# A change to a kernel

A Trainium2 kernel in raw Bass. Each change is traced through the code before it is run; then its result is given, and at the end why.

## The inputs

From the reference program:

~~~python
D_MODEL = 1024
BATCH = 1
SEQ = 256
DEPTH = 1
HEAD_DIM = 64
NSA_HEADS = 8
NSA_KV_GROUPS = 2
NSA_HPG = NSA_HEADS // NSA_KV_GROUPS
NSA_WIDTH = NSA_HEADS * HEAD_DIM
NSA_KV_WIDTH = NSA_KV_GROUPS * HEAD_DIM
CMP_LEN = 32
CMP_STRIDE = 16
CMP_HIDDEN = 2 * HEAD_DIM
SLC_BLOCK = 64
SLC_TOPN = 16
WINDOW = 512
MOBA_HEADS = 8
MOBA_WIDTH = MOBA_HEADS * HEAD_DIM
MOBA_BLOCK = 256
MOBA_TOPK = 3
TOTAL_HEADS = NSA_HEADS + MOBA_HEADS
Q_CHUNK = 32
RMS_EPS = 1e-6
COL_WIDTHS = (NSA_WIDTH, 6 * NSA_KV_WIDTH, 3 * NSA_HEADS, NSA_WIDTH, 3 * MOBA_WIDTH, MOBA_WIDTH, 2 * D_MODEL)
IN_COLS = NSA_WIDTH + 6 * NSA_KV_WIDTH + 3 * NSA_HEADS + NSA_WIDTH + 3 * MOBA_WIDTH + MOBA_WIDTH + 2 * D_MODEL
GRID_W = 64
CTX_LEN = 256
H_A = 8
KV_A = 2
G_A = H_A // KV_A
DH_A = 64
WINDOW_2 = 128
BLOCK = 128
BAND = BLOCK + 2 * WINDOW_2
H_B = 8
NOPE_B = 64
ROPE_B = 32
V_B = 64
Q_RANK = 384
KV_RANK = 256
MLA_SCALE = (NOPE_B + ROPE_B) ** -0.5
W_QA = H_A * DH_A
W_KA = KV_A * DH_A
def setup_inputs(seed=0):
    out = dict(first_inputs(seed))
    for name, value in second_inputs(seed + 1).items():
        if name != "x":
            out[name + "_2"] = value
    return out
def setup_inputs(seed=0):
    import zlib
    import numpy as np
    out = dict(_drawn_inputs(seed))
    spreads = {}
    factors = {'cmp_pe_k': 8.0,
     'ctx_2': 4.127,
     'b_mod_2': 8.0,
     'norm_attn_2': 8.0,
     'norm_ffn_2': 8.0,
     'sink_2': 8.0,
     'q_norm_2': 8.0,
     'kv_norm_2': 8.0,
     'w_q_up_2': 4.202}
    for name, (base, spread) in spreads.items():
        noise = np.random.default_rng([zlib.crc32(name.encode()), seed]).standard_normal(out[name].shape)
        drawn = base * np.exp(spread * noise) if base else spread * noise
        out[name] = __import__('jax').numpy.asarray(drawn.astype(out[name].dtype))
    for name, factor in factors.items():
        out[name] = (out[name] * factor).astype(out[name].dtype)
    return out
~~~

## The kernel

This version passes the check below. Parts that the changes do not touch are left out, as marked.

~~~python
from contextlib import ExitStack
import numpy as np
import concourse.bass as bass
from concourse import mybir
F32 = mybir.dt.float32
F32R = mybir.dt.float32r
ALU = mybir.AluOpType
ACT = mybir.ActivationFunctionType
AX_X = mybir.AxisListType.X
P = 128
S = 256
TOK = S // P
D = 1024
KC = D // P
HD = 64
EPS = 1e-6
FAR = 1e30
# ... lines 18 to 21 left out
CMPW = 16
# ... lines 23 to 30 left out
E = 16
CAP = 32
EG = 4
NG = E // EG
STREAM = (["W0", "W1", "W2", "W3", "W4", "M0", "WC", "W5", "M1", "W6", "M2", "W7", "M3", "W8", "M4", "W9", "M5",
           "WA", "M6", "W10", "M7", "W11", "M8", "WB", "M9", "C0", "WO0", "WO1", "C1", "M10", "KU0",
# ... lines 37 to 43 stand in the diff
EXPERT_CYCLE = [0, 1, 4, 5, 6, 7, 2, 3, 8]
def buffer_of(n):
    if n >= N_DENSE:
        i = n - N_DENSE
# ... lines 48 to 50 left out
HALVES = ([(name, h) for name in STREAM[N_DENSE + WHOLE:-4] for h in range(2)]
          + [(f"D{NG - 1}.{i}", h) for h in range(2) for i in range(4)])
# ... lines 53 to 57 left out
SPLIT_AFTER = {"hT01": "X2", "bG0": "X2", "bG1": "X2", "hT10": "X2"}
DENSE = ["xT00", "xT01", "xT10", "xT11", "qa0", "qa1", "kvc", "kvs", "va0", "va1", "qb0", "qb1",
         "kb0", "cH", "kb1", "cT", "vb0", "cK", "vb1", "cS", "za0", "za1", "cP", "zb0", "zb1",
         "cO0", "cO1", "gA00", "gA10", "yaT0", "gA01", "yaT1", "gA11", "modT0", "wa00", "ybT0",
         "wa10", "ybT1", "wa01", "wa11", "gB00", "gB10", "cxT00", "cxT01", "cxT10", "cxT11",
         "gB01", "gB11", "wb00", "ck0", "wb10", "mT00", "ck1", "mT10", "wb01", "wb11", "mT01",
         "modT1", "mT11", "wo00", "cc0", "cc1", "wo10", "clT", "wo01", "wo11", "ckv00", "ckv01",
         "ckv10", "hT00", "hT01", "ckv11", "bG0", "bG1", "hT10", "hT11",
# ... lines 66 to 80 stand in the diff
KEPT_AFTER = {"za1": 0, "wa11": 1, "kc2": 2}
LAST_USE = {"W0": "qa1", "W1": "kvs", "W2": "va1", "W3": "qb1", "W4": "kb1", "W5": "vb1", "W6": "za1", "W7": "zb1",
            "W8": "gA10", "W9": "gA11", "W10": "gB10", "W11": "gB11", "WA": "wa11", "WB": "wb11", "WC": "cH",
            "C0": "ck1", "C1": "cc1", "KU0": "ckv11", "WO0": "wo10", "WO1": "wo11", "X2": "xa12", "X1": "xa11",
            "X0": "xa10", "QU": "qu11", "KU1": "xkv11", "OUT0": "ou10", "OUT1": "ou11"}
# ... lines 86 to 90 left out
def schedule():
    out = []
    for name in DENSE:
# ... lines 94 to 111 left out
        if name == "xkv11":
            out += [("pair", 1), ("scale", 0), ("mask", 2), ("scale", 1)]
        if name == "qm1":
            out += [("mask", 3), ("soften", 2)]
        if name == "kx3":
            out += [("soften", 3), ("scale", 2)]
# ... lines 118 to 139 left out
def build(nc, A, out):
    ctx = ExitStack()
    with ctx:
        def sem(name):
            return ctx.enter_context(nc.semaphore(name))
        placed = {}
        def sb(name, cols):
            start = max((a + 4 * n for a, n in placed.values()), default=SBUF_START)
            assert start + 4 * cols <= SBUF_END
            placed[name] = (start, cols)
            return nc.alloc_sbuf_tensor_at(name, [P, cols], F32, offset=start)
        def parts_at(name, where, start, cols):
            return nc.alloc_sbuf_tensor_at(name, [P, cols], F32R, offset=placed[where][0] + 4 * start)
        ring = sb("ring", 2 * SLOT)
        parts = sb("parts", 2 * SLOT)
        x_sb = sb("x_sb", TOK * D)
        tz = sb("tz", 4096)
        turned = tz[:, 0:2048]
        zz = tz[:, 2048:4096]
        rows = sb("rows", TOK * D)
        tabs = sb("tabs", 4096)
        mo = sb("mo", 4096)
        qk = sb("qk", 5120)
        vvc = sb("vvc", 6656)
        modr = sb("modr", 1536)
        vv = vvc[:, 0:1536]
        vc = vvc[:, 1536:6656]
        sp = sb("sp", 1536)
        pt = sb("pt", 1536)
# ... lines 169 to 175 stand in the diff
            v = tensor[:, start:start + cols]
            return v.rearrange(pattern, **sizes) if pattern else v
# ... lines 178 to 184 stand in the diff
            if b < 2:
                return ring[:, b * SLOT:(b + 1) * SLOT]
            if b < 4:
                return parts[:, (b - 2) * SLOT:(b - 1) * SLOT]
# ... lines 189 to 230 left out
        xn = x_sb[:, :].rearrange("p (t d) -> p t d", t=TOK)
        rn = rows[:, :].rearrange("p (t d) -> p t d", t=TOK)
        uT = turned[:, :].rearrange("p (c s) -> p c s", c=KC)
        uhigh, xlow, mlow, hlow = (t_[:, :].rearrange("p (c s) -> p c s", c=KC)
# ... lines 235 to 295 left out
        oT = zz[:, :].rearrange("p (c s) -> p c s", c=KC)
# ... lines 297 to 299 left out
        bias = [view(tabs, 3072, 512), view(vc, 3584, 512), view(vc, 4096, 512)]
        pick = view(lat, 0, 512, "p (j q) -> p j q", j=4)
        nfin = gG
        xs = view(tz, 0, 1024, "p (c s) -> p c s", c=KC)
# ... lines 304 to 310 left out
        gcol = tiny(KC)
        nat = tiny(KC)
        nff = tiny(KC)
        nfc = tiny(KC)
        modc = tiny(96)
        mc = modc.rearrange("p (v q) -> p v q", v=2)
        qn = tiny(3)
        kvn = tiny(2)
        sink = tiny(8)
        iota = tiny(CAP)
        wr = tiny(KC * 32).rearrange("p (c e) -> p c e", c=KC)
        fold = tiny(E)
        cc = tiny(2 * KC)
        ccE = tiny(2 * KC)
        csil = tiny(KC * 32).rearrange("p (c v) -> p c v", c=KC)
        gates = tiny(48).rearrange("p (t i) -> p t i", t=TOK)
        ss = tiny(16)
        rs = tiny(16)
        half = tiny(4)
        mx = tiny(8).rearrange("p (u i) -> p u i", u=2)
        nm = tiny(8).rearrange("p (u i) -> p u i", u=2)
        sums = tiny(48).rearrange("p (u i) -> p u i", u=12)
        rc = tiny(48).rearrange("p (u i) -> p u i", u=12)
        cst = tiny(48).rearrange("p (i n) -> p i n", i=3)
        mx2 = tiny(32)
        nm2 = tiny(32)
        sm2 = tiny(32)
        sk2 = tiny(32)
        rc2 = tiny(32)
        scl = tiny(4 * KC).rearrange("p (i c) -> p i c", i=4)
# ... lines 341 to 346 stand in the diff
        msk = view(sp, 0, 256)
        cum = view(sp, 256, 256)
        zer = view(sp, 512, 256)
        partial = view(sp, 768, 256, "p (t s) -> p t s", t=TOK)
# ... lines 351 to 367 left out
        x_added = sem("x_added")
        spare_in = sem("spare_in")
# ... lines 370 to 379 left out
        const_in = sem("const_in")
# ... lines 381 to 395 left out
        squares = sem("squares")
        means = sem("means")
        roots = sem("roots")
        normed = sem("normed")
# ... lines 400 to 433 left out
        u_recip = sem("u_recip")
        u_norm_even = sem("u_norm_even")
        u_norm = sem("u_norm")
# ... lines 437 to 442 stand in the diff
        side_turn = sem("side_turn")
        side_a = sem("side_a")
        side_v = sem("side_v")
# ... lines 446 to 458 left out
        def D_(name):
            return DB[BANK_OF[name]]
        def filled(eng, name):
            eng.wait_ge(d_ready[BANK_OF[name]], USE_OF[name])
        def kept(eng, name):
            eng.wait_ge(d_free[BANK_OF[name]], USE_OF[name])
# ... lines 465 to 489 left out
        def leave(ins, name):
            ins.then_inc(d_free[BANK_OF[name]], 1)
        def bc(t, n):
            return t.rearrange("p (k n) -> p k n", n=1).to_broadcast([P, t.shape[1], n])
# ... lines 494 to 510 left out
        def unit_turned(eng, u, copy):
# ... lines 512 to 515 left out
            return copy(pT[u // 4 % 2][:, b, :, q * P:(q + 1) * P],
                        TB[u % 2][:, :].rearrange("p (i q) -> p i q", i=4))
        constants = ((w2k, "w2k"), (w2v, "w2v"), (cB, "cmp_bias"), (cM, "cmp_mask"), (view(vc, 4832, 32), "pe"),
                     (rope, "rope"), (nat, "norm_attn"), (nff, "norm_ffn"), (nfc, "norm_final"),
                     (qn, "q_norm"), (kvn, "kv_norm"), (iota, "iota"), (cc, "cond"),
                     (wr.rearrange("p c e -> p (c e)"), "w_router"))
        block = ctx.enter_context(nc.Block())
        @block.sync
        def _(eng):
            stream = A["stream"]
            for t in range(TOK):
                eng.dma_start(xn[:, t, :], A["x"][t * P:(t + 1) * P, :]).then_inc(x_in[t], 16)
            for n, name in enumerate(STREAM[:N_DENSE + WHOLE]):
# ... lines 529 to 543 left out
                elif b == 8:
                    filled(eng, "ou11")
                elif b == 9:
                    eng.wait_ge(x2_ready, 2 * TOK)
# ... lines 548 to 550 left out
                for piece in slot_pieces(name):
                    i, at = at, at + piece.shape[1]
                    if b == 9 and i:
                        filled(eng, "lg1")
# ... lines 555 to 558 left out
                if name == "W9":
                    kept(eng, "cO1")
                    eng.dma_start(cn, A["ctx"].rearrange("(t p) d -> p t d", p=P)).then_inc(ctx_in, 16)
                    eng.dma_start(post, A["norm_post"].to_broadcast([P, D])).then_inc(post_in, 16)
                    eng.dma_start(view(vc, 3584, 1024), A["mod_bias"][:, 512:1536]).then_inc(bias_in[1], 16)
            for k, (name, h) in enumerate(HALVES):
                n = STREAM.index(name)
                if k == 0:
                    eng.wait_ge(x_added, 1)
                else:
                    eng.wait_ge(h_used, k if k <= UNITS_IN_RING else 2 * WHOLE + k - UNITS_IN_RING + 1)
                w = SLOT // 4 if k == len(HALVES) - 1 else SLOT // 2
                eng.dma_start(half_columns(name, h, 0, w), stream[n, :, SLOT // 2 * h:SLOT // 2 * h + w])\
                   .then_inc(half_in(name, h)[0], 16)
            eng.dma_start(half_columns(name, h, w, 2 * w), stream[n, :, SLOT // 2 + w:]).then_inc(last_quarter, 16)
            for t in range(TOK):
                for h in range(2):
                    eng.wait_ge((y_first, y_ready)[h], t + 1)
                    eng.dma_start(out[t * P:(t + 1) * P, 512 * h:512 * h + 512], xn[:, t, 512 * h:512 * h + 512])\
# ... lines 578 to 580 left out
        def _(eng):
# ... lines 582 to 589 left out
            def copy(dst, src, name=None, scale=1.0):
                ins = act.activation(dst, src, ACT.Copy, scale=scale)
                if name:
                    leave(ins, name)
                return ins
            n_sq = [0]
            def sum_squares(src, k, junk):
                if n_sq[0]:
                    eng.wait_ge(squares, n_sq[0])
                act.activation(junk, src, ACT.Square, accum_out=ss[:, k:k + 1]).then_inc(squares, 1)
                n_sq[0] += 1
            for t in range(TOK):
                eng.wait_ge(x_in[t], 16)
                sum_squares(xn[:, t, :], t, pt[:, 0:D])
            def load_constants():
                for dst, name in constants:
                    eng.dma_start(dst, A[name]).then_inc(const_in, 16)
                eng.dma_start(sink, A["sink"].to_broadcast([P, 8])).then_inc(const_in, 16)
            def turned_mod(name, dst, add, mult):
                filled(eng, name)
                t = int(name[-2])
                for c in range(4):
                    k = 4 + c
                    ins = act.activation(dst[:, k, t * P:(t + 1) * P], D_(name)[:, c * P:(c + 1) * P], ACT.Identity,
                                         bias=add[:, k:k + 1], scale=mult[:, k:k + 1])
                leave(ins, name)
            def soften(u):
                eng.wait_ge(u_neg, u + 1)
                if u < 16:
                    act.activation(soft_at[u % 4], soft_at[u % 4], ACT.Exp, bias=nm2[:, u:u + 1],
                                   accum_out=sm2[:, u:u + 1]).then_inc(u_exp, 1)
                    j, b, _ = unit_of(u)
                    h = 4 * b + j
                    act.activation(sk2[:, u:u + 1], sink[:, h:h + 1], ACT.Exp, bias=nm2[:, u:u + 1]).then_inc(u_sink, 1)
                else:
                    eng.wait_ge(u_turn, u - 3)
                    act.activation(soft_at[u % 4], score_bank(u)[:, :], ACT.Exp, bias=nm2[:, u:u + 1], scale=MLA_SCALE,
                                   accum_out=sm2[:, u:u + 1]).then_inc(u_exp, 1)
            for kind, n in SCHEDULE:
                if kind == "split":
# ... lines 630 to 635 left out
                    copy(quarter(weight_parts, name, q), quarter(slot(name), name, q)).then_inc(split_a, 1)
                elif kind == "score":
                    u = n
                    eng.wait_ge(maxed, u + 1)
                    for b in range(2):
                        for q in range(TOK):
                            k = spn[:, u % 2, b, P * q:P + S * q]
                            ins = act.activation(k, k, ACT.Exp, bias=nm[:, u % 2, 2 * b + q:2 * b + q + 1],
                                                 accum_out=sums[:, u, 2 * b + q:2 * b + q + 1])
# ... lines 645 to 647 left out
                elif kind == "turn":
# ... lines 649 to 652 left out
                    copy(ptn[:, u % 2, 0, :], TB[0][:, 0:CAUSAL]).then_inc(turned_a, 1)
                elif kind == "dense":
                    name = n
                    if name in ("xT00", "xT01"):
# ... lines 657 to 660 left out
                        for c in range(4 * h, 4 * h + 4):
                            ins = act.activation(u32[:, c, 0:P], D_(name)[:, (c - 4 * h) * P:(c - 4 * h + 1) * P], ACT.Copy,
                                                 scale=gcol[:, c:c + 1])
                        leave(ins, name)
                    elif name == "xT11":
                        for h in range(2):
                            kept(eng, f"xT0{h}")
                            kept(eng, f"xT1{h}")
                            copy(uhigh[:, 4 * h:4 * h + 4, :], u32[:, 4 * h:4 * h + 4, :]).then_inc(high_ready, 1)
# ... lines 670 to 678 left out
                    elif name in ("va0", "va1"):
# ... lines 680 to 683 left out
                        if t == 1:
                            eng.wait_ge(const_in, 16 * (len(constants) + 1))
                            act.activation(ccE, cc, ACT.Tanh, scale=0.5).then_inc(cond_tanh, 1)
# ... lines 687 to 706 left out
                    elif name == "cT":
                        kept(eng, name)
                        act.activation(cE, cH, ACT.Tanh, scale=0.5).then_inc(c_act, 1)
                    elif name == "cS":
                        eng.wait_ge(c_vec, 2)
                        act.activation(cS, cS, ACT.Exp).then_inc(c_act, 1)
# ... lines 713 to 727 left out
                    elif name in ("hT01", "hT11"):
# ... lines 729 to 735 left out
                        copy(uhigh[:, 4:8, t * P:(t + 1) * P], hfull[:, 4:8, t * P:(t + 1) * P]).then_inc(high_ready, 1)
# ... lines 737 to 760 left out
                    elif name[:2] == "xa":
# ... lines 762 to 764 left out
                        copy(px[:, t, 512 * h:512 * h + w], D_(name)[:, 0:w], name)
# ... lines 766 to 770 left out
                    elif name in ("qwT0", "qwT1"):
                        filled(eng, name)
                        t = int(name[3])
                        copy(qwT[:, :, t * P:(t + 1) * P], D_(name)[:, :].rearrange("p (j s) -> p j s", j=4), name,
                             HD ** -0.5)
                    elif name[:2] == "qu":
# ... lines 777 to 779 left out
                        copy(qcat[:, t, :, :].rearrange("p h d -> p (h d)")[:, 480 * h:480 * h + w], D_(name)[:, 0:w], name)
                    elif name[:3] in ("ckv", "xkv"):
# ... lines 782 to 785 left out
                        copy(kcat[:, tk, 4 * h:4 * h + 4, 0:NOPE], src[:, :, 0:64])
                        leave(copy(vm[:, tk, 4 * h:4 * h + 4, :], src[:, :, 64:128]), name)
                        if name == "ckv11":
                            eng.wait_ge(x1_ready, 2)
                            sum_squares(xn[:, 1, :], 9, sp[:, 0:D])
                    elif name[:2] in ("qm", "kx", "kc") and int(name[2]) % 2 == 0:
                        filled(eng, name)
                        copy(mla_turned(name), D_(name)[0:QK, :].rearrange("p (h s) -> p h s", h=2), name)
            def finished(p):
                eng.wait_ge(u_pv, p + 1)
                copy(oT[:, p, :], OB[p % 2][:, 0:S]).then_inc(u_out, 1)
            for s in range(2, 17):
                if s == 2:
                    for u in range(2):
                        unit_turned(eng, u, copy).then_inc(u_turned_a, 1)
# ... lines 801 to 805 left out
                for u in (2 * s - 2, 2 * s - 1):
                    if not vector_turns(u):
                        unit_turned(eng, u, copy).then_inc(u_turned_a, 1)
            finished(7)
            def chosen(src, g):
                for c in range(4):
                    ins = act.activation(xs[:, c, :], src[:, c * P:(c + 1) * P], ACT.Identity,
                                         bias=mc[:, 0, 24 + c:25 + c], scale=scl[:, 2, c:c + 1])
# ... lines 814 to 821 stand in the diff
                    if name == "ou11":
# ... lines 823 to 832 stand in the diff
                    leave(act.activation(xs[:, c, :], D_(name)[:, 0:P], ACT.Identity,
                                         bias=mc[:, 0, 24 + c:25 + c], scale=scl[:, 2, c:c + 1]), name)
            for g in range(NG):
                experts_done(eng, "G", g)
                if g:
                    eng.wait_ge(e_h, g)
                act.activation(hE, bank[0][:, :], ACT.Tanh, scale=0.5).then_inc(e_tanh, 1)
                if g == 0:
                    eng.wait_ge(side_turn, 1)
                    copy(ohT[:, 0:2, :], bank[2][:, :].rearrange("p (g s) -> p g s", g=2)).then_inc(side_a, 1)
# ... lines 843 to 846 left out
                copy(hT, bank[0][:, :], scale=0.5).then_inc(e_hT, 1)
                if g < 2:
                    eng.wait_ge(gate_turn, g + 1)
                    copy((gF, nfin)[g][:, 0:512], bank[0][:, :]).then_inc(gate_a, 1)
# ... lines 851 to 853 left out
            for t in range(TOK):
                eng.wait_ge(times_norm, t + 1)
                eng.wait_ge(roots, 13 + t)
                act.activation(xn[:, t, 0:512], xn[:, t, 0:512], ACT.Copy, scale=rs[:, 4 + t:5 + t]).then_inc(y_first, 1)
        @block.gpsimd
        def _(eng):
# ... lines 860 to 869 left out
            for n, (k, w) in enumerate([(0, 1), (1, 1), (2, 2), (6, 2), (4, 1), (8, 1), (5, 1), (9, 1), (10, 2), (12, 2),
                                        (14, 1), (15, 1), (4, 1), (5, 1)]):
                if n == 10:
                    for u in range(16):
                        eng.wait_ge(u_exp, u + 1)
                        eng.wait_ge(u_sink, u + 1)
                        pool.tensor_tensor(sm2[:, u:u + 1], sm2[:, u:u + 1], sk2[:, u:u + 1], ALU.add).then_inc(u_summed, 1)
# ... lines 877 to 882 left out
                eng.wait_ge(means, n + 1)
                pool.tensor_tensor(rs[:, k:k + w], ss[:, k:k + w], half[:, 2:3].to_broadcast([P, w]), ALU.pow)\
                    .then_inc(roots, 1)
# ... lines 886 to 900 left out
        def _(eng):
            pe_ = nc.tensor
            def begin(name):
                if USE_OF[name] >= 2:
                    eng.wait_ge(d_free[BANK_OF[name]], USE_OF[name] - 1)
                return D_(name)
            def turn(dst, src, n=P, m=P):
                return pe_.transpose(dst, src, ident[0:n, 0:n])
            def turn_tiles(name, src, cols=P):
                o = begin(name)
                for c in range(4):
                    ins = turn(o[:, c * P:(c + 1) * P], src[:, c * P:(c + 1) * P])
                ins.then_inc(d_ready[BANK_OF[name]], 1)
# ... lines 914 to 944 left out
            def done(ins, name):
                ins.then_inc(d_ready[BANK_OF[name]], 1)
# ... lines 947 to 959 left out
            def dense(name):
                if name[:2] == "xT":
# ... lines 962 to 965 left out
                    eng.wait_ge(normed, t + 1)
# ... lines 967 to 1057 left out
                elif name[:3] == "cxT":
                    t, h = int(name[3]), int(name[4])
                    eng.wait_ge(normed, 3 + t)
# ... lines 1061 to 1108 left out
                elif name[:2] == "hT":
                    t, h = int(name[2]), int(name[3])
                    eng.wait_ge(normed, 5 + t)
# ... lines 1112 to 1206 left out
            for kind, n in SCHEDULE:
# ... lines 1208 to 1240 left out
                elif kind == "pv":
# ... lines 1242 to 1254 left out
                    for b in range(2):
# ... lines 1256 to 1258 left out
                        pe_.matmul(o[:, 0:64], pr[:, 0:P], v[:, 0, c:c + HD], start=True, stop=True)
                        pe_.matmul(o[:, 64:128], pr[:, P:2 * P], v[:, 0, c:c + HD], start=True, stop=False)
                        ins = pe_.matmul(o[:, 64:128], pr[:, 2 * P:3 * P], v[:, 1, c:c + HD], start=False, stop=True)
                    ins.then_inc(pvs, 1)
            def latent_scores(s):
# ... lines 1264 to 1267 left out
                for u in (2 * s, 2 * s + 1):
                    h, q = (u - 16) // 2, u % 2
                    pe_.matmul(score_bank(u)[:, :], qmT[0:QK, h, q * P:(q + 1) * P], kmT[0:QK, h, :], start=True, stop=True)\
# ... lines 1271 to 1283 left out
            def pair_pv(p, tiles):
                if 0 in tiles:
                    turned_out(eng, 4 * p + 2)
                    turned_out(eng, 4 * p + 3)
# ... lines 1288 to 1294 stand in the diff
                            v = (pc[:, i, P + HD * b:P + HD * (b + 1)] if i < 2 else
                                 xv[:, (i - 2) * P + HD * b:(i - 2) * P + HD * (b + 1)])
                        else:
                            v = vm[:, i, 2 * (p - 4) + b, :]
                        ins = pe_.matmul(OB[p % 2][HD * b:HD * b + HD, 0:S], v, pT[p % 2][:, b, i, :], start=(i == 0),
# ... lines 1300 to 1320 stand in the diff
                    begin(name)
# ... lines 1322 to 1339 stand in the diff
                    eng.wait_ge(aff_ready, 2)
                    begin(name)
                    for t in range(TOK):
                        ins = turn(D_(name)[0:E, t * P:(t + 1) * P], aff[:, t, :])
                    done(ins, name)
                elif name == "slT":
                    for x in ("rT01", "rT10", "rT11", "lg1"):
                        kept(eng, x)
                    eng.wait_ge(x2_ready, 2 * TOK)
                    for t in range(TOK):
                        for h in range(2):
                            ins = pe_.matmul(bank[4 + 2 * t + h][:, :], ident[:, :], xn[:, t, 512 * h:512 * h + 512],
# ... lines 1352 to 1355 left out
                    eng.wait_ge(slots_ready, 1)
                    begin(name)
                    for t in range(TOK):
                        ins = turn(D_(name)[:, t * E:(t + 1) * E], cum[0:E, t * P:(t + 1) * P], E)
# ... lines 1360 to 1365 stand in the diff
            def gather(o, g, chunks):
                for i, c in enumerate(chunks):
                    for t in range(TOK):
                        ins = pe_.matmul(o[:, i * P:(i + 1) * P], rn[:, t, c * P:(c + 1) * P], oh[:, t, g * P:(g + 1) * P],
                                         start=(t == 0), stop=(t == TOK - 1))
                return ins
            def first_output(h, first, last):
                name = f"ou0{h}"
                if first == 0:
                    arrived(eng, f"OUT{h}")
                    eng.wait_ge(u_exp, 30)
                    begin(name)
                w = weights(f"OUT{h}", KC, 512)
                for c in range(first, last):
                    eng.wait_ge(u_out, c + 1)
                    ins = pe_.matmul(D_(name)[:, :], oT[:, c, 0:P], w[:, c, :], start=(c == 0), stop=(c == KC - 1))
                if last == KC:
# ... lines 1383 to 1388 stand in the diff
                    if ahead < 8:
                        window_scores(ahead)
                    elif ahead < 16:
# ... lines 1392 to 1402 left out
            first_output(0, 6, KC)
            first_output(1, 6, KC)
            for name in TAIL[:-4]:
                tail(name)
                unread(WARM.get(name, 0), bank[3])
            def scattered(g, t, h, a=0, w=512):
                return pe_.matmul(bank[4 + 2 * t + h][:, a:a + w], ohT[:, g, t * P:(t + 1) * P],
                                  yE[:, 512 * h + a:512 * h + a + w], start=False,
                                  stop=(g == NG - 1 and a + w == 512))
            def second_products(where, e, i, h, a, w):
                name = f"D{NG - 1}.{i}"
                c = 512 * e + a if (h, name) != (1, STREAM[-1]) else 1024 * (a // 256) + 256 * e
                return pe_.matmul(where[32 * e:32 * e + 32, a:a + w], hT[:, i * P + 32 * e:i * P + 32 * e + 32],
                                  half_columns(name, h, c, c + w), start=(i == 0), stop=(i == 3),
                                  tile_position=(0, 32 * e))
            for g in range(NG):
                for m, b in (("G", 0), ("U", 1)):
                    if g == 0:
                        kept(eng, ("afT", "gx7")[b])
# ... lines 1422 to 1425 left out
                    for i in range(4):
# ... lines 1427 to 1433 left out
                        for k in range(2):
                            half_arrived(eng, f"{m}{g}.{i}", k)
                            c = 2 * i + k
                            for e in range(EG):
                                ins = pe_.matmul(bank[b][32 * e:32 * e + 32, :], xs[:, c, e * CAP:(e + 1) * CAP], w[e][k],
# ... lines 1439 to 1488 left out
            for i in range(4):
                half_arrived(eng, f"D{g}.{i}", 0)
# ... lines 1491 to 1495 left out
            for i in range(4):
                half_arrived(eng, f"D{g}.{i}", 1)
# ... lines 1498 to 1517 left out
        def _(eng):
            dve = nc.vector
            steps = [0]
            n_mean = [0]
# ... lines 1522 to 1525 left out
            def mean_root(k, w, width, n_squares):
                eng.wait_ge(squares, n_squares)
                dve.tensor_scalar(ss[:, k:k + w], ss[:, k:k + w], 1.0 / width, EPS, ALU.mult, ALU.add).then_inc(means, 1)
                n_mean[0] += 1
                eng.wait_ge(roots, n_mean[0])
# ... lines 1531 to 1542 stand in the diff
                for c in range(4):
                    k = 4 * h + c
                    o, i = dst[:, k, t * P:(t + 1) * P], D_(name)[:, c * P:(c + 1) * P]
                    if add is None:
                        ins = dve.tensor_scalar(o, i, mult[:, k:k + 1], None, ALU.mult)
                    else:
                        ins = dve.tensor_scalar(o, i, mult[:, k:k + 1], add[:, k:k + 1], ALU.mult, ALU.add)
                leave(ins, name)
            def normalise(t, k, n_squares, dst=rn):
                mean_root(k + t, 1, D, n_squares)
                dve.tensor_scalar(dst[:, t, :], xn[:, t, :], rs[:, k + t:k + t + 1], None, ALU.mult).then_inc(normed, 1)
            def block1_norm(t):
                mean_root(4 + t, 1, D, 5 + 2 * t)
                eng.wait_ge(post_in, 16)
                own(dve.scalar_tensor_tensor(rn[:, t, :], rn[:, t, :], rs[:, 4 + t:5 + t], post, ALU.mult, ALU.mult))
                dve.tensor_tensor(xn[:, t, :], xn[:, t, :], rn[:, t, :], ALU.add).then_inc(x1_ready, 1)
                eng.wait_ge(x1_ready, t + 1)
            def rotate(x, t, heads, n, at):
# ... lines 1561 to 1568 left out
                for f in range(2):
                    ins = dve.tensor_tensor(b5[:, :, :, f, :], x5[:, :, :, 1 - f, :],
                                            s4[:, :, :, f, :].to_broadcast([P, heads, 2, n]), ALU.mult)
                own(ins)
                return dve.tensor_tensor(x, a, b, ALU.add)
# ... lines 1574 to 1577 left out
            def late_x(t):
# ... lines 1579 to 1584 left out
                eng.wait_ge(squares, i)
                dve.tensor_scalar(ss[:, i:i + 1], ss[:, i:i + 1], 1.0 / QR, EPS, ALU.mult, ALU.add)
                dve.tensor_scalar(ss[:, i + 1:i + 2], ss[:, i + 1:i + 2], 1.0 / KVR, EPS, ALU.mult, ALU.add)\
                   .then_inc(means, 1)
                n_mean[0] += 1
                eng.wait_ge(roots, n_mean[0])
                dve.tensor_scalar(px[:, t, CQ:CQ + QR], px[:, t, CQ:CQ + QR], rs[:, i:i + 1], None, ALU.mult)
                dve.tensor_scalar(px[:, t, CKV:CKV + KVR], px[:, t, CKV:CKV + KVR], rs[:, i + 1:i + 2], None, ALU.mult)\
# ... lines 1593 to 1677 left out
            for kind, n in SCHEDULE:
# ... lines 1679 to 1699 left out
                elif kind == "mod kept":
                    eng.wait_ge(mod_used, 4 * n + 4)
                    eng.wait_ge(bias_in[min(n, 1)], 16)
                    dve.tensor_tensor(mod[:, n, :], MB[:, :], bias[n], ALU.add).then_inc(mod_kept, 1)
# ... lines 1704 to 1710 left out
                elif kind == "context":
# ... lines 1712 to 1716 left out
                    for t in range(TOK):
                        dve.tensor_scalar(cn[:, t, :], cn[:, t, :], rs[:, 2 + t:3 + t], None, ALU.mult)\
                           .then_inc(normed, 1)
                elif kind == "dense":
# ... lines 1721 to 1749 left out
                    elif name == "va1":
# ... lines 1751 to 1753 left out
                        eng.wait_ge(const_in, 16 * (len(constants) + 1))
# ... lines 1755 to 1799 left out
                    elif name == "cS":
# ... lines 1801 to 1805 left out
                        dve.tensor_tensor(s3, s3, bc(cst[:, 0, :], CMPW), ALU.subtract).then_inc(c_vec, 1)
# ... lines 1807 to 1834 left out
                    elif name[:2] == "wb":
# ... lines 1836 to 1842 left out
                        dve.tensor_tensor(m, m, e, ALU.add).then_inc(m_ready, 1)
# ... lines 1844 to 1864 left out
                    elif name == "clT":
# ... lines 1866 to 1868 left out
                        leave(ins, name)
# ... lines 1870 to 1878 left out
                    elif name[:2] == "hT":
                        t, h = int(name[2]), int(name[3])
                        c, q = slice(4 * h, 4 * h + 4), slice(t * P, (t + 1) * P)
                        if h == 0:
                            turned_mod(name, hfull, mc[:, 0, 0:8], scl[:, 0, :])
# ... lines 1884 to 1896 left out
                    elif name == "kwT":
                        filled(eng, name)
                        leave(dve.tensor_copy(kwin, D_(name)[:, :]), name)
                        dve.tensor_copy(xv.rearrange("p (t d) -> p t d", t=TOK), px[:, :, VA:VA + P])
                    elif name[:2] in ("lq", "lk"):
# ... lines 1902 to 1904 left out
                        leave(dve.tensor_tensor(dst[:, :, t * P:(t + 1) * P],
                                                D_(name)[:, 0:n_ * P].rearrange("p (c s) -> p c s", c=n_), bc(w, P),
# ... lines 1907 to 1910 left out
                        rope_q(int(name[2]))
                    elif name[:2] in ("qm", "kx", "kc") and int(name[2]) % 2 == 1:
                        filled(eng, name)
# ... lines 1914 to 1919 stand in the diff
                        unit_neg(u)
                        if 3 <= u - 2 < 16:
                            unit_scale(u - 2)
# ... lines 1923 to 1929 left out
            def chosen(src, g):
                for i in range(4):
                    c = 4 + i
# ... lines 1933 to 1946 stand in the diff
            for i in range(2, 4):
                own(dve.tensor_tensor(fold, fold, ident[:, 32 * i:32 * i + E], ALU.add))
            for name in TAIL:
                if name == "ou11":
                    partial_logits(0)
                    softened(0)
                if name[:2] == "ou":
# ... lines 1954 to 1956 left out
                    filled(eng, name)
                    r = rn[:, t, 512 * h:512 * h + 512]
                    x = xn[:, t, 512 * h:512 * h + 512]
# ... lines 1960 to 1973 stand in the diff
                    softened(1)
                elif name == "afT":
                    dve.memset(zer[0:E], 0.0)
                    filled(eng, name)
                    leave(dve.tensor_copy(affT[0:E], D_(name)[0:E, 0:S]), name)
                    kept(eng, name)
                    cur = affT
                    for i in range(CAP // 8):
                        dve.max(top8[0:E], cur[0:E]).then_inc(top_found, 1)
                        eng.wait_ge(top_found, i + 1)
                        nxt = work if cur is affT else affT
                        own(dve.match_replace(nxt[0:E], top8[0:E], cur[0:E], -1.0))
                        cur = nxt
                    own(dve.tensor_scalar(msk[0:E], cur[0:E], 0.0, None, ALU.is_lt))
                    own(dve.tensor_tensor_scan(cum[0:E], msk[0:E], zer[0:E], 0.0, ALU.add, ALU.add))
                    dve.tensor_tensor(cum[0:E], cum[0:E], msk[0:E], ALU.mult).then_inc(slots_ready, 1)
                elif name == "slT":
                    filled(eng, name)
                    leave(dve.tensor_copy(slt, D_(name)[:, 0:2 * E].rearrange("p (t e) -> p t e", t=TOK)), name)
                    kept(eng, name)
                    for lo, n_ in ((0, EG), (EG, E - EG)):
                        for t in range(TOK):
                            ins = dve.tensor_tensor(oh[:, t, lo * CAP:(lo + n_) * CAP].rearrange("p (e s) -> p e s", e=n_),
                                                    bc(slt[:, t, lo:lo + n_], CAP), over(iota, n_), ALU.is_equal)
                        ins.then_inc(oh_ready, 1)
                elif name[:2] == "gx" and int(name[2]) % 2 == 0:
                    filled(eng, name)
                    c = int(name[2])
                    leave(dve.tensor_scalar(xs[:, c, :], D_(name)[:, 0:P], scl[:, 2, c:c + 1], mc[:, 0, 24 + c:25 + c],
                                            ALU.mult, ALU.add), name)
                elif name == "gx7":
                    eng.wait_ge(oh_ready, 2)
                    for t in range(TOK):
                        ins = dve.tensor_tensor(ohv[:, t, :].rearrange("p (e s) -> p e s", e=E),
                                                oh[:, t, :].rearrange("p (e s) -> p e s", e=E), bc(aff[:, t, :], CAP), ALU.mult)
                    ins.then_inc(oh_ready, 1)
            for g in range(NG):
                eng.wait_ge(e_tanh, g + 1)
                own(dve.scalar_tensor_tensor(hA, hE, 1.0, bank[0][:, :], ALU.add, ALU.mult))
# ... lines 2013 to 2035 left out
            def final_mean(t):
                eng.wait_ge(squares, 19 + t)
                dve.scalar_tensor_tensor(ss[:, 4 + t:5 + t], ss[:, 4 + t:5 + t], 1.0 / D, ss[:, t:t + 1],
                                         ALU.mult, ALU.add).then_inc(means, 1)
            for t in range(TOK):
                first_half(t, 17 + t)
                dve.tensor_tensor(xn[:, t, 0:512], bank[4 + 2 * t][:, :], nfin[:, 0:512], ALU.mult).then_inc(times_norm, 1)
# ... lines 2043 to 2049 left out
            for t in range(TOK):
                eng.wait_ge(roots, n_mean[0] + t + 1)
                dve.scalar_tensor_tensor(xn[:, t, 512:1024], bank[5 + 2 * t][:, :], rs[:, 4 + t:5 + t], nfin[:, 512:1024],
                                         ALU.mult, ALU.mult).then_inc(y_ready, 1)
def shape_tables():
# ... lines 2055 to 2067 left out
    bias = np.full((P, 2, 4, 2, CMPW), -FAR, np.float32)
# ... lines 2069 to 2167 left out
~~~

## The check

Each version is built for the chip and then run in the instruction-level simulator with its race detector on. The run must end, and the outputs must be finite and agree with the reference within bounds. A version can fail by a data race, a semaphore race, a deadlock, NaN or inf, wrong values, a read of memory that it has not written, or a refusal by the build. The simulator fills memory that was never written with NaN and refuses most reads of bytes that still belong to an earlier tile.

## Change 1, to the kernel above

~~~diff
--- before.py
+++ after.py
@@ -37,7 +37,7 @@
            "X2", "M11", "X1", "X0", "QU", "KU1", "OUT0", "OUT1"]
           + [f"{m}{g}.{i}" for g in range(NG) for m in ("G", "U", "D") for i in range(4)])
 N_DENSE = STREAM.index("G0.0")
-WARM = {"ou11": 28, "rT11": 10, "ls1": 8}
+WARM = {"ou11": 8, "rT11": 5, "ls1": 10, "lg1": 2}
 BUFFERS = 10
 SECOND = STREAM.index("WA")
 LATE = {"WO0": 1, "WO1": 4, "C1": 0, "M10": 1, "KU0": 0, "X2": 1, "M11": 5, "X1": 0, "X0": 1, "QU": 0, "KU1": 1, "OUT0": 2, "OUT1": 3}
@@ -66,15 +66,15 @@
          "kc0", "kc1", "kc3", "xa02", "kc2", "xa12", "modT2", "xa01", "xa11", "xa00", "lq0",
          "xa10", "lq1", "lk0", "lk1", "qu00", "qu01", "xkv00", "xkv01", "qwT0", "qu10", "qwT1", "kwT",
          "qu11", "xkv10", "xkv11", "qm0", "qm1", "qm2", "qm3", "kx0", "kx1", "kx2", "kx3"]
-TAIL = ["ou00", "ou01", "ou10", "rT00", "rT01", "ou11", "rT10", "rT11", "lg1", "ls1", "afT", "slT", "gx0", "gx1", "gx2", "gx3",
+TAIL = ["ou00", "ou01", "ou10", "rT00", "rT01", "rT10", "ou11", "rT11", "lg1", "ls1", "afT", "slT", "gx0", "gx1", "gx2", "gx3",
         "gx4", "gx5", "gx6", "gx7"]
 ROUTER = {"xT10": 2, "xT11": 3, "cxT00": 2, "cxT01": 3, "cxT10": 4, "cxT11": 5, "mT01": 2, "modT1": 3, "mT11": 4,
           "hT00": 6, "hT01": 5, "modT2": 2, "lq0": 2, "lq1": 3, "lk0": 2, "lk1": 3, "afT": 0, "slT": 1,
-          "rT00": 2, "rT01": 3, "rT10": 4, "rT11": 5, "lg0": 6, "ls0": 7, "hT10": 2, "hT11": 3, "kc0": 4, "kc1": 5, "qm0": 4, "qm1": 5, "kx0": 6, "kx1": 7, "lg1": 6, "ls1": 7,
+          "rT00": 2, "rT01": 3, "rT10": 4, "rT11": 5, "lgb": 7, "lg0": 6, "ls0": 7, "hT10": 2, "hT11": 3, "kc0": 4, "kc1": 5, "qm0": 4, "qm1": 5, "kx0": 6, "kx1": 7, "lg1": 6, "ls1": 7,
           **{f"gx{c}": (2, 7, 1)[c % 3] for c in range(KC)}}
 GROUPS = [name for name in DENSE + TAIL if name not in ROUTER]
 BANK_OF = {name: n % 2 for n, name in enumerate(GROUPS)} | ROUTER
-ORDER = DENSE + ["lg0", "ls0"] + TAIL
+ORDER = DENSE + ["lgb", "lg0", "ls0"] + TAIL
 USE_OF = {name: sum(BANK_OF[m] == BANK_OF[name] for m in ORDER[:n + 1]) for n, name in enumerate(ORDER)}
 MOD_AFTER = {"qb1": 0, "cT": 1, "za0": 2, "za1": 3, "cO1": 4, "gA11": 5, "wa10": 6, "wa11": 7,
              "gB10": 8, "gB11": 9, "clT": 10, "bG1": 11}
@@ -169,7 +169,7 @@
         lat = sb("lat", 2176)
         ident = sb("ident", P)
         rope = lat[:, 1792:2176]
-        small = sb("small", 1400)
+        small = sb("small", 1460)
         late_slot = nc.alloc_sbuf_tensor_at("late_slot", [P, 3072], F32, offset=placed["vvc"][0] + 4 * SLOT)
         used = {}
         def view(tensor, start, cols, pattern=None, **sizes):
@@ -178,7 +178,7 @@
         def tiny(cols):
             a = used.get("small", 0)
             used["small"] = a + cols
-            assert a + cols <= 1400
+            assert a + cols <= 1460
             return small[:, a:a + cols]
         def slot(name):
             b = BUFFER[STREAM.index(name)]
@@ -341,6 +341,8 @@
         aff = tiny(32).rearrange("p (t e) -> p t e", t=TOK)
         slt = tiny(32).rearrange("p (t e) -> p t e", t=TOK)
         rst = tiny(8)
+        logit = tiny(2 * E).rearrange("p (t e) -> p t e", t=TOK)
+        shift = tiny(E)
         affT = view(pt, 1024, 256)
         work = view(pt, 1280, 256)
         top8 = tiny(8)
@@ -437,6 +439,8 @@
         x2_ready = sem("x2_ready")
         logit_max = sem("logit_max")
         aff_ready = sem("aff_ready")
+        exp_done = sem("exp_done")
+        wr_scaled = sem("wr_scaled")
         top_found = sem("top_found")
         slots_ready = sem("slots_ready")
         oh_ready = sem("oh_ready")
@@ -814,8 +818,13 @@
                 return ins
             def soft(t):
                 eng.wait_ge(logit_max, t + 1)
-                leave(act.activation(aff[:, t, :], D_(f"ls{t}")[:, 0:E], ACT.Exp, bias=rst[:, t:t + 1],
-                                     accum_out=rst[:, 2 + t:3 + t]), f"ls{t}")
+                act.activation(aff[:, t, :], logit[:, t, :], ACT.Exp, bias=rst[:, t:t + 1],
+                               accum_out=rst[:, 2 + t:3 + t]).then_inc(exp_done, 1)
+            def normed_rows(t):
+                eng.wait_ge(roots, 11 + t)
+                for h in range(2):
+                    cols = slice(512 * h, 512 * h + 512)
+                    act.activation(rn[:, t, cols], xn[:, t, cols], ACT.Copy, scale=rs[:, 14 + t:15 + t]).then_inc(normed, 1)
             for name in TAIL:
                 if name[:2] == "ou":
                     t, h = int(name[2]), int(name[3])
@@ -823,10 +832,15 @@
                         soft(0)
                     eng.wait_ge(x2_ready, 2 * t + h + 1)
                     sum_squares(xn[:, t, 512 * h:512 * h + 512], 14 + t if h else t, sp[:, 0:512])
-                elif name in ("rT01", "rT11"):
-                    turned_mod(name, uT, mc[:, 0, 24:32], scl[:, 2, :])
+                elif name in ("rT01", "rT10"):
+                    filled(eng, name)
+                    t, h = int(name[2]), int(name[3])
+                    copy(uT[:, 4 * h:4 * h + 4, t * P:(t + 1) * P], D_(name)[:, :].rearrange("p (c s) -> p c s", c=4), name)
+                    if name == "rT01":
+                        normed_rows(0)
                 elif name == "ls1":
                     soft(1)
+                    normed_rows(1)
                 elif name[:2] == "gx" and int(name[2]) % 2:
                     filled(eng, name)
                     c = int(name[2])
@@ -1288,7 +1302,7 @@
                     if p >= 2:
                         eng.wait_ge(u_out, p - 1)
                     else:
-                        kept(eng, f"kx{p}")
+                        kept(eng, ("kx0", "lgb")[p])
                 for i in tiles:
                     for b in range(2):
                         if p < 4:
@@ -1300,21 +1314,28 @@
                                          stop=(i == 3), tile_position=(0, HD * b))
                 if 3 in tiles:
                     ins.then_inc(u_pv, 1)
-            def logits(t):
+            def logits(t, h):
                 name = f"lg{t}"
-                for h in range(2):
-                    kept(eng, f"rT{t}{h}")
-                begin(name)
-                for c in range(KC):
+                if (t, h) == (0, 0):
+                    eng.wait_ge(wr_scaled, 1)
+                kept(eng, f"rT{t}{h}")
+                if h == 0:
+                    begin(name)
+                for c in range(4 * h, 4 * h + 4):
                     a = 32 * (c % 4)
                     ins = pe_.matmul(D_(name)[a:a + 32, 0:P], wr[:, c, :], uT[:, c, t * P:(t + 1) * P], start=(c < 4),
                                      stop=(c >= 4), tile_position=(0, a))
-                done(ins, name)
+                if h == 1:
+                    done(ins, name)
             def logit_sums(t):
                 name = f"ls{t}"
                 kept(eng, f"lg{t}")
                 begin(name)
                 done(pe_.matmul(D_(name)[:, 0:E], partial[:, t, :], fold, start=True, stop=True), name)
+            def turned_rows(name):
+                t, h = int(name[2]), int(name[3])
+                eng.wait_ge(x2_ready, 2 * t + h + 1)
+                turn_tiles(name, xn[:, t, 512 * h:512 * h + 512])
             def tail(name):
                 if name[:3] == "ou1":
                     t, h = int(name[2]), int(name[3])
@@ -1322,18 +1343,22 @@
                     w = weights(f"OUT{h}", KC, 512)
                     for c in range(KC):
                         if name == "ou11" and c == 4:
-                            logits(0)
+                            logits(0, 0)
+                            logits(0, 1)
+                        if name == "ou11" and c == 5:
+                            turned_rows("rT10")
                         if name == "ou11" and c == 6:
                             logit_sums(0)
                         ins = pe_.matmul(D_(name)[:, :], oT[:, c, t * P:(t + 1) * P], w[:, c, :], start=(c == 0),
                                          stop=(c == KC - 1))
                     done(ins, name)
                 elif name[:2] == "rT":
-                    t, h = int(name[2]), int(name[3])
-                    eng.wait_ge(normed, 7 + 2 * t + h)
-                    turn_tiles(name, rn[:, t, 512 * h:512 * h + 512])
+                    if name == "rT11":
+                        logits(1, 0)
+                    if name != "rT10":
+                        turned_rows(name)
                 elif name == "lg1":
-                    logits(1)
+                    logits(1, 1)
                 elif name == "ls1":
                     logit_sums(1)
                 elif name == "afT":
@@ -1360,6 +1385,7 @@
                     done(ins, name)
                 elif name[:2] == "gx":
                     if name == "gx0":
+                        eng.wait_ge(normed, 10)
                         eng.wait_ge(oh_ready, 1)
                     begin(name)
                     done(gather(D_(name), 0, [int(name[2])]), name)
@@ -1383,6 +1409,13 @@
                     done(ins, name)
             for s in range(2, 17):
                 if s == 2:
+                    kept(eng, "modT1")
+                    eng.wait_ge(const_in, 16 * (len(constants) + 1))
+                    begin("lgb")
+                    for c in range(KC):
+                        ins = pe_.matmul(D_("lgb")[:, 0:E], mc[:, 0, 24 + c:25 + c].to_broadcast([P, P]), wr[:, c, 0:E],
+                                         start=(c == 0), stop=(c == KC - 1))
+                    done(ins, "lgb")
                     unit_turn(0)
                     unit_turn(1)
                 for ahead in (2, 3) if s == 2 else (s + 1,):
@@ -1531,12 +1564,6 @@
             def first_half(k, n_squares):
                 eng.wait_ge(squares, n_squares)
                 own(dve.tensor_scalar(ss[:, k:k + 1], ss[:, k:k + 1], 1.0 / D, EPS, ALU.mult, ALU.add))
-            def half_root(k, k_first, n_squares):
-                eng.wait_ge(squares, n_squares)
-                dve.scalar_tensor_tensor(ss[:, k:k + 1], ss[:, k:k + 1], 1.0 / D, ss[:, k_first:k_first + 1],
-                                         ALU.mult, ALU.add).then_inc(means, 1)
-                n_mean[0] += 1
-                eng.wait_ge(roots, n_mean[0])
             def turned_mod(name, dst, add, mult):
                 filled(eng, name)
                 t, h = int(name[-2]), int(name[-1])
@@ -1914,6 +1941,10 @@
                         leave(dve.tensor_copy(mla_turned(name), D_(name)[0:QK, :].rearrange("p (h s) -> p h s", h=2)),
                               name)
             for s in range(2, 17):
+                if s == 3:
+                    filled(eng, "lgb")
+                    leave(dve.tensor_copy(shift, D_("lgb")[:, 0:E]), "lgb")
+                    dve.tensor_tensor(wr, wr, bc(scl[:, 2, :], 32), ALU.mult).then_inc(wr_scaled, 1)
                 if s < 16:
                     for u in (2 * s, 2 * s + 1):
                         unit_max(u)
@@ -1933,14 +1964,23 @@
                     ins = dve.tensor_scalar(xs[:, c, :], src[:, i * P:(i + 1) * P], scl[:, 2, c:c + 1],
                                             mc[:, 0, 24 + c:25 + c], ALU.mult, ALU.add)
                 return ins
+            def half_mean(t):
+                eng.wait_ge(squares, 14 + 2 * t)
+                dve.scalar_tensor_tensor(ss[:, 14 + t:15 + t], ss[:, 14 + t:15 + t], 1.0 / D, ss[:, t:t + 1],
+                                         ALU.mult, ALU.add).then_inc(means, 1)
+                n_mean[0] += 1
             def partial_logits(t):
                 filled(eng, f"lg{t}")
                 leave(dve.tensor_copy(partial[:, t, :], D_(f"lg{t}")[:, 0:P]), f"lg{t}")
             def softened(t):
                 name = f"ls{t}"
                 filled(eng, name)
-                dve.tensor_reduce(rst[:, t:t + 1], D_(name)[:, 0:E], AX_X, ALU.max, negate=True).then_inc(logit_max, 1)
+                eng.wait_ge(roots, 11 + t)
+                leave(dve.scalar_tensor_tensor(logit[:, t, :], D_(name)[:, 0:E], rs[:, 14 + t:15 + t], shift, ALU.mult, ALU.add),
+                      name)
                 kept(eng, name)
+                dve.tensor_reduce(rst[:, t:t + 1], logit[:, t, :], AX_X, ALU.max, negate=True).then_inc(logit_max, 1)
+                eng.wait_ge(exp_done, t + 1)
                 own(dve.reciprocal(rst[:, 4 + t:5 + t], rst[:, 2 + t:3 + t]))
                 dve.tensor_scalar(aff[:, t, :], aff[:, t, :], rst[:, 4 + t:5 + t], None, ALU.mult).then_inc(aff_ready, 1)
             own(dve.tensor_tensor(fold, ident[:, 0:E], ident[:, 32:32 + E], ALU.add))
@@ -1960,14 +2000,15 @@
                     leave(dve.tensor_tensor(r, D_(name)[:, :], gG[:, 512 * h:512 * h + 512], ALU.mult), name)
                     kept(eng, name)
                     dve.tensor_tensor(x, x, r, ALU.add).then_inc(x2_ready, 1)
-                    if h == 1:
-                        half_root(14 + t, t, 14 + 2 * t)
-                        for w in range(2):
-                            cols = slice(512 * w, 512 * w + 512)
-                            dve.tensor_scalar(rn[:, t, cols], xn[:, t, cols], rs[:, 14 + t:15 + t], None, ALU.mult)\
-                               .then_inc(normed, 1)
-                elif name in ("rT00", "rT10"):
-                    turned_mod(name, uT, mc[:, 0, 24:32], scl[:, 2, :])
+                    if name == "ou01":
+                        half_mean(0)
+                elif name in ("rT00", "rT11"):
+                    filled(eng, name)
+                    t, h = int(name[2]), int(name[3])
+                    leave(dve.tensor_copy(uT[:, 4 * h:4 * h + 4, t * P:(t + 1) * P],
+                                          D_(name)[:, :].rearrange("p (c s) -> p c s", c=4)), name)
+                    if name == "rT11":
+                        half_mean(1)
                 elif name == "lg1":
                     partial_logits(1)
                 elif name == "ls1":
~~~

### Trace

1. Hunks in order.
- `WARM`: new counts of `unread` matmuls on `bank[3]`.
- `TAIL`: `rT10` moves before `ou11`. `lgb` joins on bank 7, and in `ORDER` it precedes `lg0`.
- `small` goes from 1400 to 1460 columns. New names are `logit` (32), `shift` (16) and semaphores `exp_done` and `wr_scaled`.
- ACT: `soft` reads `logit`. `normed_rows` writes `rn` and increments `normed`. `rT01` and `rT10` are plain copies to `uT`.
- PE: `pair_pv` waits on `lgb`; `logits` is split in halves; `turned_rows` reads `xn`; `gx0` waits `normed` 10; the `lgb` matmuls run at s == 2.
- DVE: `half_root` becomes `half_mean`. At s == 3 it writes `shift` and scales `wr`. `softened` forms `logit`. `rT00` and `rT11` become copies.

2. Algebra. The old logit was wr·(scl·rs·x + mc). The new one is rs·((wr·scl)·x) + wr·mc. `lgb` has lhsT `mc[:, 0, 24 + c:25 + c].to_broadcast([P, P])`, so every output partition holds Σ mc·wr for 16 experts over c = 0..7. `shift` is the same on all partitions, as the per-token add needs. Is `wr` still unscaled when `lgb` reads it? DVE runs `filled(eng, "lgb")` before the in-place multiply, and `done` sits on the last matmul. Matmuls complete in program order, says the Trainium skill's TensorE page, so all eight reads are over. Scaled reads wait: `eng.wait_ge(wr_scaled, 1)`. Values close.

3. Operands of `lgb`. `wr` arrives by DMA; PE waits `const_in` for all constants plus the sink. `mc` 24..31 falls in the second group of 16 if each mod turn carries four 512-column pieces; PE waits `kept(eng, "modT1")`. The copy is left out. `begin("lgb")` also waits for `kx1`, whose release is on DVE after the mod turns in its order. The stationary operand is [128,128] with column step 0 and the moving one [128,16], one bank. `bc(scl[:, 2, :], 32)` is [P,8,32], matching `wr`; both inputs span partition 0 up.

4. Bank 7. Bank 7 order is kx1, lgb, ls0, ls1, gx1 and so on. Could OB[1] collide with `lgb`? Pair 1 now waits `("kx0", "lgb")[p]`, and `lgb` itself followed `kx1`. `ls0` begins on lgb's free count, while the later OB[1] reads are covered by `u_out` up to 8 in `first_output`. Does pair 1 hang? DVE frees `lgb` at s == 3, after only the s == 2 work, and PE issued `lgb` at the head of its s == 2. No cycle.

5. Space. `small`: the old tiles fit 1400, so at most 1448 of 1460. With SLOT = KC·512 = 4096 the columns are 16384 + 2048 + 4096 + 2048 + 4096 + 4096 + 5120 + 6656 + 3·1536 + 2176 + 128 + 1460 = 52916, or 211664 bytes. The skill's SBUF page gives about 208 KiB, leaving about 1,200 bytes. `SBUF_START` and `SBUF_END` are left out; the growth is 240 bytes.

6. Tail order for deadlock. PE: ou10, rT00, rT01, then ou11 with logits(0,0) and (0,1) at c = 4, rT10 at c = 5, ls0 at c = 6; then logits(1,0), rT11, logits(1,1), ls1.
DVE: ou00, ou01, half_mean(0), ou10, rT00, partial 0, softened 0, ou11, rT11, half_mean(1), partial 1, softened 1.
ACT: squares for ou00, ou01, ou10; rT01; normed_rows(0); rT10; soft(0); ou11 squares; soft(1); normed_rows(1).
Does soft(0) sit behind something DVE owes? ACT's rT10 needs PE at c = 5, which needs `x2_ready` 3 (DVE at ou10) and lg0 inputs from rT00 (DVE) and rT01 (ACT), all earlier. PE's c = 6 needs `kept lg0`, given by `partial_logits(0)`. DVE then waits `roots` 11 and `exp_done` 1, and ACT reaches soft(0) after `logit_max` 1. rT11 needs `x2_ready` 4, given after ou11. It drains.

7. Counts. Pool's list at n = 10 is (14,1), so `roots` 11 is column 14; n = 11 gives 12 for column 15. `half_mean` increments `means` and `n_mean` twice, so the final waits 13 and 14 hold. Squares: 14 after ou01, 16 after ou11, the values that `half_mean` waits for. `normed`: DVE gave 2 + 2 + 2 = 6 and ACT gives 4, so `gx0` waits 10. Could ACT's increments meet the `hT` waits of 5 and 6? `normed_rows(0)` follows `x2_ready`, which needs tail matmuls that PE issues after those waits. No.

8. `rn` accesses. DVE stores r in `rn` and adds it to `x`, incrementing `x2_ready` on the add. ACT waits `x2_ready` 2 (then 4) before its squares and `roots` 11 (12) before writing `rn`. The tail's `rT` transposes no longer read `rn`. `gather` starts at gx0, behind `normed` 10, which covers both rows and both halves.

9. `softened`. One PSUM tensor input, with `rs` and `shift` from SBUF: legal. `leave` then `kept` puts a wait before the reduction reads `logit`; `logit_max` covers ACT. ACT's exponent writes `aff` and `rst[2 + t]`, and `exp_done` covers DVE's reciprocal. `shift` was written on DVE without an immediate own wait, yet the Trainium skill warns that DVE drain is no fence. Closing chain: pair 1 on PE waits `kept lgb`, and DVE later waits for output groups that PE finishes after it.

10. Split logits. lg1 is opened by (1,0), with rT11 on bank 5 and warm matmuls on bank 3 between, then closed by (1,1). c < 4 start in four quadrants and c ≥ 4 add; nothing else in bank 6 clears bits. `begin` of lg1 needs lg0 freed. Warm matmuls on `bank[3]` come after ou11, when logits(0,0) has passed `kept rT00`. The body of `unread` is left out.

11. `uT` and PSUM reuse. rT10 lands earlier, in the t = 1 columns; chunks 0..7 of t = 0 interleave with them and are written even earlier, after all `u_out`. Its bank 4 held earlier transposes, all consumed before u_out 8. slT's preloads wait rT01, rT10, rT11 and lg1, and afT's `aff_ready` 2 covers ls1. `xs` overlaps `uT` but is written after gx groups that follow the logits on PE.

12. No fault was found. The riskiest access is the in-place scaling of `wr` against the `lgb` matmuls and the later logits, closed by `filled(eng, "lgb")` and `eng.wait_ge(wr_scaled, 1)`. Remaining doubt is in unseen lines: the SBUF bounds and the mod copy. The forecast is a pass.

Verdict before the run: it passes the check (chance of passing: 83 in 100).

### Result

The version failed with a data race.

~~~text
RaceCondition: Single-core race (core 0)
WRITE(x_sb_51) without proper synchronization with prior op READ(x_sb_51) which is Activation instruction #360, but this WRITE is only synchronized with Activation instructions through #359. The current op is SDMA packets on HWDGE queue of SP (qSPDynamicHW) engines 0,1,2,3,4,5,6,7,8,9,10,11,12,13,14,15 (#58 on engine 0).
Prior Instruction I-1046 : ACT Activation wait:S[roots]>=12 out=[dt.float32@rows_53_set+1024:[[2048, 128], [1, 512]]] in=[dt.float32@x_sb_51_set+1024:[[2048, 128], [1, 512]], 0, dt.float32@small_63_set+812:[[1460, 128], [1, 1]], 0] func=ActivationFunctionType.Copy  update:S[normed]++1
Current Instruction I-186 :  SP DMACopy wait:S[x_added]>=1 out=[dt.float32@x_sb_51_set:[[2048, 128], [1, 2048]]] in=[dt.float32@in_stream_set+25690112:[[4096, 128], [1, 2048]]] queue=qSPDynamicHW mode=Copy oob_is_err=True cce_op=AluOpType.bypass single_packet=False ant_dge_precooked=True  update:S[spare_in]+=16
~~~

## Trying a fix

The write is the SP queue's DMA of the first entry of `HALVES` into `x_sb`, which waits only for `x_added` at 1. The unsynchronised read is ACT's #360, the `h == 0` copy of `normed_rows(1)`: it waits for `roots` 12 and reads 512 columns of `xn` from 1024. ACT is covered only through #359, likely the exponent in `soft(1)`, reached through `aff_ready` 2, `afT` and `slT`. The line that increments `x_added` is left out; it likely follows the `slT` matmuls that read `xn`. Formerly DVE wrote the normalised rows before that chain. The change's line `normed_rows(1)` puts ACT's reads after `soft(1)`, outside it. The repair has to order this DMA behind both copies. All four ACT copies increment `normed`, whose total is 10, the count at `gx0`. Waiting on SP keeps the `slT` matmuls free, and SP issues every later half after this wait.

~~~diff
--- before.py
+++ after.py
@@ -570,4 +570,5 @@
                 if k == 0:
                     eng.wait_ge(x_added, 1)
+                    eng.wait_ge(normed, 10)
                 else:
                     eng.wait_ge(h_used, k if k <= UNITS_IN_RING else 2 * WHOLE + k - UNITS_IN_RING + 1)
~~~

`normed` reaches 10 only after DVE's six increments and ACT's four, so every read of `xn` by `normed_rows` is over before the first half lands. The copies need `roots` 12 and `soft(1)`, neither of which needs a load from `HALVES`, so no cycle forms. No count changes and no space is added. What remains is a second race hidden by this one, in left-out buffer reuse or around `lgb`; a pass is likely. Chance of passing: 85 in 100.

The patched version passed the check.

The run confirms that the wait on `normed` closes the race and starts no deadlock; the patched version was not run on a chip. The patch cures the fault and keeps the change whole. The overlap of the first half's load with the copies in `normed_rows(1)`, which it forbids, was the race itself. Where `x_added` is incremented stays a guess at left-out lines. No other printed place calls for the same mend.

## Why change 1 failed

The rule is the check's own: a write must be ordered after every earlier read of its bytes. Before the change PE's `rT` turns waited for `7 + 2 * t + h`, which put DVE's read of `xn` ahead of `slT`. The Trainium skill's architecture page calls unsynchronised access a real hazard, so a chip could fill `rn` from weights and gather wrong rows; that was not run.

The trace in hindsight. Step 8 is where the question was left out. What it says of `rn` holds, but it treated `rn` as the only contested buffer and closed on `gx0`'s wait for `normed` 10, without asking who overwrites the source, `xn`. That wait stands on PE, and the first half's DMA on SP, held only by `x_added`, is not ordered behind it.

The printed code offered the lead: `if k == 0: eng.wait_ge(x_added, 1)` guards a DMA, and `slT` multiplies `ident` by `xn` into banks 4 to 7 after `eng.wait_ge(x2_ready, 2 * TOK)`, which speaks for the residual only. Step 11 even noted that afT's `aff_ready` 2 covers `ls1`, without seeing that this chain ends at `exp_done` and that `normed_rows(1)` comes after it in ACT's `ls1` branch. That the first half lands in `x_sb` is not printed in the kernel, but the guard's name and the matmuls on `xn` point there.

Step 12 then ranked `wr` as the riskiest access and missed this moved read.

To carry over. When a read moves to another engine or later in the program, list who next overwrites its source and follow that writer's wait back to the exact instruction it covers; a wait that protects the result protects the source only if the source's next writer is ordered behind it too.
